# A change to a kernel

A Trainium2 kernel in raw Bass. Each change is traced through the code before it is run; then its result is given, and at the end why.

## The inputs

From the reference program:

~~~python
D_MODEL = 1024
BATCH = 1
SEQ = 512
DEPTH = 2
N_MEM = 256
HEAD_DIM = 64
ROPE_DIM = HEAD_DIM // 4
ROPE_THETA = 500000.0
RMS_EPS = 1e-6
N_TOK_HEADS = 12
N_MEM_HEADS = 4
MIX_WIDTH = (N_TOK_HEADS + N_MEM_HEADS) * HEAD_DIM
MEM_Q = N_MEM_HEADS * HEAD_DIM
D_FF = ((8 * D_MODEL // 3 + 255) // 256) * 256
Q_BLOCK = 128
DSA_KV_RANK = 128
DSA_NOPE = HEAD_DIM - ROPE_DIM
IDX_HEADS = 8
IDX_DIM = 64
DSA_TOPK_MAX = 256
DSA_COLS = [N_TOK_HEADS * HEAD_DIM, DSA_KV_RANK, ROPE_DIM,
            IDX_HEADS * IDX_DIM, IDX_DIM, IDX_HEADS, MEM_Q]
NSA_GROUPS = 2
NSA_HPG = N_TOK_HEADS // NSA_GROUPS
CMP_LEN = 32
CMP_STRIDE = 16
CMP_HIDDEN = 128
SLC_LEN = 64
SLC_TOP_MAX = 16
WIN = 512
NSA_Q_BLOCK = 64
FORCE_SCORE = 1e9
NSA_KV = NSA_GROUPS * HEAD_DIM
NSA_COLS = [N_TOK_HEADS * HEAD_DIM, NSA_KV, NSA_KV, NSA_KV, NSA_KV, NSA_KV, NSA_KV,
            N_TOK_HEADS * 3, MEM_Q]
N_A = (DEPTH + 1) // 2
N_B = DEPTH // 2
N_MIXERS = 2
N_GLA_LAYERS = (DEPTH + 1) // 2
def setup_inputs(seed=0):
    out = dict(first_inputs(seed))
    for name, value in second_inputs(seed + 1).items():
        if name != "x":
            out[name + "_2"] = value
    return out
def setup_inputs(seed=0):
    import zlib
    import numpy as np
    out = dict(_drawn_inputs(seed))
    spreads = {}
    factors = {'mem_norm': 8.0,
     'dsa_ckv_norm': 4.453,
     'nsa_cmp_pos_k': 64.0,
     'gla_b_gate_up_2': 8.0,
     'swa_sinks_2': 8.0,
     'ffn_norm': 3.913,
     'nsa_cmp_pos_v': 5.606,
     'nsa_cmp_k_w1': 4.038,
     'nsa_cmp_k_w2': 3.84}
    for name, (base, spread) in spreads.items():
        noise = np.random.default_rng([zlib.crc32(name.encode()), seed]).standard_normal(out[name].shape)
        drawn = base * np.exp(spread * noise) if base else spread * noise
        out[name] = __import__('jax').numpy.asarray(drawn.astype(out[name].dtype))
    for name, factor in factors.items():
        out[name] = (out[name] * factor).astype(out[name].dtype)
    return out
~~~

## The kernel

This version passes the check below. Parts that the changes do not touch are left out, as marked.

~~~python
from contextlib import ExitStack
import numpy as np
import concourse.bass as bass
from concourse import mybir
F32 = mybir.dt.float32
F32R = mybir.dt.float32r
BF16 = mybir.dt.bfloat16
I32 = mybir.dt.int32
ALU = mybir.AluOpType
ACT = mybir.ActivationFunctionType
AX = mybir.AxisListType
P = 128
SEQ, D, N_MEM, DEPTH = 512, 1024, 256, 2
KT = D // P
# ... lines 15 to 17 left out
RANK, IDX_HEADS, IDX_DIM, TOPK = 128, 8, 64, 128
# ... lines 19 to 23 left out
GLA_HEADS, GLA_CHUNK = 4, 64
N_CHUNK = SEQ // GLA_CHUNK
# ... lines 26 to 33 left out
GAINS = ["attn0", "attn1", "ffn0", "ffn1", "final", "mem0", "mem1", "mixpre0", "mixpre1", "mixpost0",
# ... lines 35 to 44 left out
def plan():
# ... lines 46 to 76 left out
    return [j for job in jobs for j in ([job, (inverse_of(job[0]), 0)] if job[0].startswith("sum.") and
                                        "mlppre" not in job[0] else [job])]
# ... lines 79 to 81 left out
for _n, (_name, _c) in enumerate(JOBS):
# ... lines 83 to 89 left out
for _late in ["inv.ffn0", "inv.attn1", "inv.ffn1", "inv.mixpre0", "inv.x"] + [f"goinv{h}" for h in range(4)]:
    INVERSES.insert(INVERSES.index("inv.mixpost0"), _late)
INVERSES.insert(INVERSES.index("inv.mixpost1"), "inv.mixpre1")
# ... lines 93 to 98 stand in the diff
FIRST = {
         "mlppre0": "mup00.0", "mixpre1": "sk", "mlppre1": "mup10.0"}
SUMS = ["attn0", "mem", "ffn0", "attn1", "ffn1", "final", "mixpost0", "mlppre0", "mlppost0",
        "mixpre1", "mixpost1", "mlppre1", "mlppost1"]
SUMMED = ["mixpost0", "mlppost0", "mixpost1", "mlppost1"]
UNITS = [("dsa", 48), ("mem0", 16), ("nsa0", 54), ("nsa1", 54), ("mem1", 16), ("swa0", 32), ("swa1", 32)]
UNIT0 = {n: sum(c for _, c in UNITS[:k]) for k, (n, _) in enumerate(UNITS)}
STAGED = {"dsa": 0, "mem0": 12, "nsa0": 16, "nsa1": 22, "mem1": 28, "swa0": 32, "swa1": 40}
# ... lines 107 to 125 left out
def attention_stream(eng, passes, begin, pair_of_heads):
    for n, (kind, pairs, pair) in enumerate(passes):
        per = PER_PAIR[kind]
        follow = passes[n + 1] if n + 1 < len(passes) else None
# ... lines 130 to 147 left out
def program(nc, A):
    with ExitStack() as ctx:
        def sb(name, shape, dt=F32, where=ctx):
            return where.enter_context(nc.sbuf_tensor(name, shape, dt))
        def sem(name):
            return ctx.enter_context(nc.semaphore(name))
# ... lines 154 to 245 left out
        with ExitStack() as s:
            sq_q = sb("sq_q", [P, KT, SEQ], where=s)
            sk = sb("sk", [P, SEQ], where=s)
# ... lines 249 to 256 left out
        with ExitStack() as s:
            m = sb("m", [P, KT, SEQ], where=s)
            with ExitStack() as s2:
                gained = sb("gained", [P, KT // 2, SEQ], where=s2)
# ... lines 261 to 264 left out
        h_hi = sb("h_hi", [P, KT, SEQ], F32R)
        h_lo = sb("h_lo", [P, KT, SEQ], F32R)
        tmp = sb("tmp", [P, 2, SEQ])
        sq = sb("sq", [P, 2, SEQ])
        sqacc = sb("sqacc", [P, SEQ])
# ... lines 270 to 274 left out
        ident = sb("ident", [P, P])
# ... lines 276 to 303 left out
        bank = [ctx.enter_context(nc.psum_tensor(f"bank{b}", [P, SEQ], F32)) for b in range(8)]
        score_bank, probT_bank, o_bank = bank[2:4] + bank[0:2], bank[4:6], bank[6:8]
# ... lines 306 to 309 left out
        def index_bank(n):
            return bank[2 + n % 6]
        late_sum_bank, late_inverse_bank = bank[6], bank[7]
        rstd_late = spare
        x_root_bank, gate_bank = bank[5], bank[2:5] + bank[6:7]
        def concat_of(n):
            return (cat_hi, cat_lo) if n < 2 else (h_hi, h_lo)
# ... lines 317 to 322 stand in the diff
        raw_loaded = [sem(f"raw_loaded{b}") for b in range(RAW)]
        hi_ready, lo_ready = sem("hi_ready"), sem("lo_ready")
# ... lines 325 to 333 left out
        gate_normed, silu_done, up_normed = sem("gate_normed"), sem("silu_done"), sem("up_normed")
        gain_made = sem("gain_made")
# ... lines 336 to 342 stand in the diff
        dsa_masked = sem("dsa_masked")
        q_staged, pos0_staged = sem("q_staged"), sem("pos0_staged")
# ... lines 345 to 365 left out
        def col(name, k=0):
            n = GAINS.index(name) * KT + k if name in GAINS else len(GAINS) * KT + EXTRA.index(name)
            return cols[:, n:n + 1]
# ... lines 369 to 377 left out
        def of(name):
            return bank[JOB[name] % 2]
# ... lines 380 to 447 left out
        def _(pool):
            def rest(t, per=0, i=0):
                pool.wait_ge(hi_ready, t + 1 + per * i)
                nc.gpsimd.tensor_tensor(w_lo[:, t % RING, :], w_raw[:, t % RAW, :],
                                        w_hi[:, t % RING, :].bitcast(F32), ALU.subtract).then_inc(lo_ready, 1)
# ... lines 453 to 463 left out
            def stage(hh, kind, pair, u, i):
                rows = slice(HD * hh, HD * hh + HD)
                before = STAGED[kind] + 2 * pair + hh + 2 * i
                if not isinstance(before, int) or before:
                    pool.wait_ge(q_staged, before)
                if kind.startswith("mem"):
                    wait_evacuated(pool, f"q{kind}.{pair}")
                    source, rstd = (qmem0, rstd_dsa) if kind == "mem0" else (qmem1, rstd_nsa)
                    nc.gpsimd.tensor_tensor(q_plain[rows, :], source[rows, pair, :], rstd[rows, :], ALU.mult).then_inc(q_staged, 1)
# ... lines 473 to 483 left out
            def add_sink(kind, pair, u, i):
                head, four = heads_before(kind, u), slice(slot_of(kind, u), slot_of(kind, u) + TT)
                pool.wait_ge(sink_ready, head + 1 + 2 * i)
                nc.gpsimd.tensor_tensor(oscale[:, four], psum_p[:, four], sinkexp[:, four], ALU.add).then_inc(sum_ready, 1)
            def pair_of_heads(per, at):
                for hh in range(2):
                    half = range(hh * per // 2, (hh + 1) * per // 2)
                    if at(0)[0].startswith("swa"):
                        add_sink(*at(half[0]))
                    if at(per):
# ... lines 494 to 518 stand in the diff
                tile = score[qt - 1][:, :]
                nc.gpsimd.memset(tile[:, 0:qt * P], 0.0).then_inc(idx_chain, 1)
                nc.gpsimd.tensor_copy(tile[:, qt * P:n], masks[:, P:2 * P]).then_inc(idx_chain, 1)
                pool.wait_ge(idx_chain, 2 * (qt - 1))
                for h in range(IDX_HEADS):
# ... lines 524 to 529 left out
                    nc.gpsimd.tensor_tensor(tile, tile, weighed[c % 2][:, 0:n], ALU.add).then_inc(idx_added, 1)
# ... lines 531 to 536 left out
            for passes, after, first, heads, names in ((STREAMS[0], "wo0.0", 2, 12, []),
                                                (STREAMS[1], "wo1.0", 14, 24, ["mlppre0", "mixpre1"]),
# ... lines 539 to 544 left out
                    attention_begin(at)
                    rests(end - 1, end)
                    pool.wait_ge(q_split, heads)
# ... lines 548 to 554 stand in the diff
                if per or n >= 2:
                    pe.wait_ge(evacuated[n % 2], n // 2 + per // 2 * i)
            def chunk_ready(t, per=0, i=0):
                pe.wait_ge(lo_ready, t + 1 + per * i)
            def three(out, w, xs, first, last, swap=False):
                (wh, wl), (xh, xl) = w, xs
                for n, (a, b) in enumerate(((wh, xh), (wh, xl), (wl, xh))):
                    if swap:
# ... lines 563 to 577 stand in the diff
                for k in range(KT):
                    normed(norm, k)
                    r = nc.tensor.matmul(out, slot(t, k)[0], xs[1][:, k, :], start=False, stop=k == KT - 1)
# ... lines 581 to 587 stand in the diff
                for k in range(0 if norm else KT):
                    if cat == "gla":
                        pe.wait_ge(go_split, k + 1)
                    elif cat:
# ... lines 592 to 598 stand in the diff
                t = CHUNK[name]
                assert t % RING < RING - 1
                bank_free(JOB[name])
                chunk_ready(t + 1)
                for n, a in enumerate(tiles):
                    for k in range(KT):
                        w = [part[:, t % RING:t % RING + 2, k * P:(k + 1) * P] for part in (w_hi, w_lo)]
                        xs = (hs[0][:, k, a * P:(a + 1) * P], hs[1][:, k, a * P:(a + 1) * P])
                        out = of(name)[:, n * 2 * P:(n + 1) * 2 * P].rearrange("p (c n) -> p c n", c=2)
                        r = three(out, w, xs, k == 0, k == KT - 1, swap=True)
                r.then_inc(*((chunks_used, 2) if chunks else (small_done, 1)))
            def to_tokens(name, tile):
                job = f"{name}T"
                bank_free(JOB[job])
# ... lines 613 to 616 left out
                for a in range(TT):
                    r = nc.tensor.transpose(of(job)[:, a * P:(a + 1) * P], tile[:, a * P:(a + 1) * P], ident[:, :])
                r.then_inc(small_done, 1)
# ... lines 620 to 627 stand in the diff
                        r = nc.tensor.matmul(of(job)[:, a:a + 1], src[:, a * P:(a + 1) * P], ones[:, 0:1],
# ... lines 629 to 636 stand in the diff
                return r
            def inverse_roots(job, n=SEQ):
                job = inverse_of(job)
                bank_free(JOB[job])
                pe.wait_ge(inverse_ready, INVERSES.index(job) + 1)
                spread(of(job), inv_root, n // P).then_inc(small_done, 1)
# ... lines 643 to 651 stand in the diff
                    r = nc.tensor.matmul(late_sum_bank[:, a:a + 1], sum_tile(name)[:, a * P:(a + 1) * P], ones[:, 0:1], start=True, stop=True)
                r.then_inc(late_sum, 1)
# ... lines 654 to 656 left out
            def rope(name):
                job = f"rope.{name}"
                bank_free(JOB[job])
                wait_evacuated(pe, name)
                nc.tensor.matmul(of(job)[:, :], perm[:, :], rope_tile(name)[0], start=True, stop=True).then_inc(small_done, 1)
# ... lines 662 to 755 left out
            def concat(prefix, kind, units):
                o_tok = output_of(kind)
                pe.wait_ge(o_done, 2 + units)
                for j in range(KT):
                    name = f"{prefix}.{j}"
                    if j >= 2:
                        filler(2, bank[2])
                    bank_free(JOB[name])
                    for a in range(TT):
                        r = nc.tensor.transpose(of(name)[:, a * P:(a + 1) * P], o_tok[:, a, j * P:(j + 1) * P], ident[:, :])
                    r.then_inc(small_done, 1)
            def up(prefix, tiles, norm):
                n0, t0 = JOB[f"{prefix}.0"], CHUNK[f"{prefix}.0"]
                def products(u, i=0):
                    bank_free(n0 + u, 4, i)
                    chunk_ready(t0 + u, 4, i)
                    out = bank[(n0 + u) % 2][:, :]
                    for k in range(KT):
# ... lines 774 to 780 stand in the diff
                    for u in range(4):
                        products(u, i)
            def up_late(prefix, tiles, norm):
                n0, t0 = JOB[f"{prefix}.0"], CHUNK[f"{prefix}.0"]
                def tile(u, i=0):
                    bank_free(n0 + u, 4, i)
                    chunk_ready(t0 + u, 4, i)
                    return bank[(n0 + u) % 2][:, :]
                def products(out, u, ks):
                    for k in ks:
                        r = three(out, slot(t0 + u, k), (h_hi[:, k, :], h_lo[:, k, :]), k == 0, k == KT - 1)
                    return r
                after_norm(tile(0), t0, (h_hi, h_lo), norm).then_inc(chunks_used, 1)
                sum_late(norm)
# ... lines 795 to 803 left out
            def down(prefix, hi, lo, tiles, per_tile, step, before):
                n0, t0 = JOB[f"{prefix}.0"], CHUNK[f"{prefix}.0"]
                with pe.Fori(0, KT // step) as i:
                    for j in range(step):
                        bank_free(n0 + j, step, i)
                        for c in range(per_tile):
# ... lines 810 to 812 left out
                            for k in range(ks_):
                                f = c * KT + k
                                if j == 0:
                                    pe.wait_ge(act_ready, before + f + 1)
# ... lines 817 to 1002 left out
            def gla_states(h):
# ... lines 1004 to 1006 left out
                last = N_CHUNK - 1
                if h:
                    pe.wait_ge(state_made, last * h)
                for n in range(last):
                    o = GLA_CHUNK * (n % 2)
                    if n >= 5:
                        pe.wait_ge(state_made, last * h + n - 4)
# ... lines 1014 to 1033 left out
            for stage, h in GLA_STAGES:
                if stage == "gate" and h == 5:
                    around("gg5", {4: lambda: gla_states(3)})
                elif stage == "gate":
                    column_tile(f"gg{h}")
# ... lines 1039 to 1044 left out
                elif stage == "sum":
                    gla_sum(h)
                elif stage == "norm":
                    pe.wait_ge(inverse_ready, INVERSES.index(f"goinv{h}") + 1)
                    if h:
                        pe.wait_ge(group_normed, 2 * h)
# ... lines 1051 to 1057 stand in the diff
                    column_tile("sq0")
                    to_tokens("sv", diag)
                    for j in range(1, KT):
                        column_tile(f"sq{j}")
# ... lines 1062 to 1068 left out
                for j in range(KT):
                    column_tile(f"mix{l}.{j}", (h_hi, h_lo) if l else (gla_hi, gla_lo), cat=None if j else "scat" if l else "gla")
                sum_squares(f"mixpost{l}")
                for half in range(2):
                    up(f"mup{l}{half}", HALF_FT, None if half else f"mlppre{l}")
                    if half:
# ... lines 1075 to 1080 stand in the diff
            def split(t, per=0, i=0):
                act.wait_ge(raw_loaded[t % RAW], 16 * (t // RAW + 1) + 16 * per // RAW * i)
                if per or t >= RING:
                    act.wait_ge(chunks_used, t - RING + 1 + per * i)
                nc.scalar.activation(w_hi[:, t % RING, :], w_raw[:, t % RAW, :], ACT.Copy).then_inc(hi_ready, 1)
# ... lines 1086 to 1094 left out
            def move(name, out, src=None, func=ACT.Copy, **how):
                product(name)
                nc.scalar.activation(out, of(name)[:, 0:SEQ] if src is None else src, func, **how).then_inc(evacuated[JOB[name] % 2], 1)
            def square(k, name, src, n=SEQ, ready=None, later=0):
                b = 9 * SUMS.index(name)
# ... lines 1100 to 1102 left out
            def deviation(job, n=SEQ, scale=1.0):
                if job[4:] in ROOTED:
                    wait_evacuated(act, job)
                    nc.scalar.activation(root[:, :], inv_root[:, :], ACT.Sqrt).then_inc(root_ready, 1)
# ... lines 1107 to 1118 stand in the diff
                wait_product(act, name)
                nc.scalar.activation(out, of(name)[:, 0:SEQ] if src is None else src, ACT.Copy, **how).then_inc(evacuated[JOB[name] % 2], 1)
            def root_late(name, n=TT):
# ... lines 1122 to 1128 left out
            def index_logits(qt, between):
# ... lines 1130 to 1137 left out
                for h in range(IDX_HEADS):
# ... lines 1139 to 1146 left out
                    nc.scalar.activation(weighed[n % 2][:, 0:n_], relu_l[:, n % 2, 0:n_], ACT.Identity,
                                         scale=widx[:, qt, h:h + 1]).then_inc(idx_weighed, 1)
            def round_queries(kind, j, tile):
                for part, hi, _ in both_heads(kind, j, tile):
                    nc.scalar.activation(hi, part, ACT.Copy).then_inc(q_rounded, 1)
            def round_keys(raw, hi):
                for part, _, to, _ in both_groups(raw, hi):
                    nc.scalar.activation(to, part, ACT.Copy).then_inc(k_rounded, 1)
            def exponentials(kind, pair, u, i):
# ... lines 1156 to 1164 left out
                nc.scalar.activation(prob[:, g % 2, 0:n], score_bank[bank_of(kind, u)][:, 0:n], ACT.Exp, bias=nmax[:, s4:s4 + 1],
                                     scale=1.0 if kind.startswith("mem") else -1.0, accum_out=psum_p[:, s4:s4 + 1]).then_inc(probs_ready, 1)
# ... lines 1167 to 1170 left out
            def move_transposed(kind, pair, u, i):
# ... lines 1172 to 1176 left out
                nc.scalar.activation(probT[:, g % 2, 0:n], probT_bank[g % 2][:, 0:n], ACT.Copy).then_inc(probT_ready[g % 2], 1)
# ... lines 1178 to 1189 left out
            def concat(prefix, n):
                hi, _ = concat_of(n)
                for j in range(KT):
                    name = f"{prefix}.{j}"
                    product(name)
                    nc.scalar.activation(hi[:, j, :], of(name)[:, :], ACT.Copy).then_inc(cat_rounded, 1)
            def loop(t0, steps, per, body):
# ... lines 1197 to 1201 left out
                if over:
                    last = steps - 1
# ... lines 1204 to 1228 left out
            def down(prefix, per_tile, step, name, src):
                t0, n0 = CHUNK[f"{prefix}.0"], JOB[f"{prefix}.0"]
                def body(i, ahead):
                    for j in range(step):
# ... lines 1233 to 1237 left out
                        if name in ("attn1", "final"):
                            scale = gains_at(name, j + step * i) if name == "attn1" else both_gains[:, bass.ds(j + step * i, 1)]
                            nc.scalar.activation(h_hi[:, bass.ds(step * i + j, 1), :].rearrange("p a n -> p (a n)"), tile, ACT.Identity,
                                                 scale=scale).then_inc(gain_rounded, 1)
                        nc.scalar.activation(sq[:, j % 2, :], tile, ACT.Square).then_inc(sq_done, 1)
                        if name == "final":
                            act.wait_ge(gained_sq_added, j + 1 + step * i)
                            nc.scalar.activation(tmp[:, j % 2, :], tile, ACT.Square,
                                                 scale=cols[:, bass.ds(GAINS.index("final") * KT + j + step * i, 1)]).then_inc(gained_sq_done, 1)
# ... lines 1247 to 1302 left out
            move_now("widxT", widx[:, :, :], of("widxT")[:, :].rearrange("p (a n) -> p a n", a=TT)[:, :, 96:96 + IDX_HEADS],
                     scale=IDX_HEADS ** -0.5 * IDX_DIM ** -0.5)
# ... lines 1305 to 1344 left out
            for l in range(DEPTH):
                if l == 1:
# ... lines 1347 to 1387 left out
                    def values(name, first):
                        product(name)
                        for n in range(2):
                            r = nc.scalar.activation(v_nsa[:, first + n, :], of(name)[:, n * 2 * P:(n + 1) * 2 * P], ACT.Identity,
                                                     scale=inv_root[:, first + n:first + n + 1])
# ... lines 1393 to 1422 left out
            def gate_exponentials(h):
# ... lines 1424 to 1426 left out
                nc.scalar.activation(g_ab[:, :], gate_bank[h][:, :], ACT.Abs, bias=col(f"gla_b{h}")).then_inc(g_absed, 1)
                act.wait_ge(g_absed, h + 1)
                nc.scalar.activation(g_ab[:, :], g_ab[:, :], ACT.Exp, scale=-1.0).then_inc(act_step, 1)
# ... lines 1430 to 1433 left out
                nc.scalar.activation(g_exp[:, :], g_cum[:, :], ACT.Exp, scale=1.0 / GATE_NORM).then_inc(g_exped, 1)
                nc.scalar.activation(g_inv[:, :], g_cum[:, :], ACT.Exp, scale=-1.0 / GATE_NORM).then_inc(g_exped, 1)
                act.wait_ge(g_diffed, h + 1)
                nc.scalar.activation(g_end[:, :], g_end[:, :], ACT.Exp, scale=1.0 / GATE_NORM).then_inc(g_exped, 1)
            def gla_values(h, part):
                name, first = f"gv{h}.{part}", 2 * (part == "b")
                product(name)
                for n in range(2):
                    r = nc.scalar.activation(gv[:, first + n, 2 * h * P:(2 * h + 2) * P], of(name)[:, n * 2 * P:(n + 1) * 2 * P], ACT.Identity,
                                             scale=mean_sq[:, first + n:first + n + 1])
# ... lines 1444 to 1455 left out
            for stage, h in GLA_STAGES:
# ... lines 1457 to 1463 left out
                elif stage == "outputs":
                    for j in range(2):
# ... lines 1466 to 1469 left out
                        nc.scalar.activation(g_o[j][:, h, :], of(name)[:, :], ACT.Copy).then_inc(act_step, 1)
# ... lines 1471 to 1473 left out
                elif stage == "split":
                    wait_product(act, "go3.1")
                    for j in range(2):
                        act.wait_ge(go_made, 2 * h + j + 1)
                        nc.scalar.activation(gla_hi[:, 2 * h + j, :], gsilu[:, 2 * h + j, :], ACT.Copy).then_inc(go_rounded, 1)
            for l in range(DEPTH):
# ... lines 1480 to 1498 left out
                for j in range(KT):
                    split_ahead(CHUNK[f"mix{l}.{j}"])
# ... lines 1501 to 1518 stand in the diff
        def _(dve):
            steps = [0]
# ... lines 1521 to 1526 left out
            def add_square(k, name, n=SEQ, per=0, i=0):
                b = SUMS.index(name)
# ... lines 1529 to 1531 left out
                nc.vector.tensor_tensor(acc, acc, square_of(name, k, n), ALU.add).then_inc(sq_added, 1)
            def roots_on_diagonal(job, n=SEQ):
                a = n // P
                if job[4:] in ROOTED:
                    wait_product(dve, job)
                    nc.vector.tensor_tensor(inv_root[:, :], of(job)[:, 0:TT], eps_out[:, :], ALU.add).then_inc(evacuated[JOB[job] % 2], 1)
                    dve.wait_ge(root_ready, ROOTED.index(job[4:]) + 1)
                wait_evacuated(dve, job)
# ... lines 1540 to 1549 left out
            def inverse(job, n=SEQ):
                roots_on_diagonal(job, n)
                wait_product(dve, inverse_of(job))
                return of(inverse_of(job))[:, 0:n]
            def release(job):
                dve.sem_inc(evacuated[JOB[inverse_of(job)] % 2], 1)
            def rope(name, tables=(rope_c, rope_s)):
# ... lines 1557 to 1562 left out
                if name in TURNED:
                    dve.wait_ge(turned, TURNED.index(name) + 1)
                    step(nc.vector.tensor_tensor(turned_bank(name)[:, :], turned_bank(name)[:, :], tables[1][:, :], ALU.mult))
                    nc.vector.tensor_tensor(out, t[:, 0, :], turned_bank(name)[:, :], ALU.add).then_inc(roped, 1)
                    return
                else:
                    job = f"rope.{name}"
                    wait_product(dve, job)
                    nc.vector.tensor_tensor(t[:, 1, :], of(job)[:, :], tables[1][:, :], ALU.mult).then_inc(evacuated[JOB[job] % 2], 1)
                    dve.wait_ge(dve_step, steps[0])
                    wait_evacuated(dve, job)
                nc.vector.tensor_tensor(out, t[:, 0, :], t[:, 1, :], ALU.add).then_inc(roped, 1)
# ... lines 1575 to 1586 left out
            def rest_of_queries(kind, j, tile):
                dve.wait_ge(q_rounded, 2 * (split_queries(kind)[2] + j) + 2)
                for part, hi, lo in both_heads(kind, j, tile):
                    nc.vector.tensor_tensor(lo, part, hi.bitcast(F32), ALU.subtract).then_inc(q_split, 1)
            def rest_of_keys(n, raw, hi, lo):
                dve.wait_ge(k_rounded, n + 1)
                nc.vector.tensor_tensor(lo, raw, hi.bitcast(F32), ALU.subtract).then_inc(k_split, 1)
            def rest_of_both(before, raw, hi, lo):
                dve.wait_ge(k_rounded, before + 4)
                for part, rounded, _, (to, g) in both_groups(raw, hi):
                    nc.vector.tensor_tensor(lo[to, g, :], part, rounded.bitcast(F32), ALU.subtract).then_inc(k_split, 1)
            def masked_minimum(src, mask, least, s4):
                dve.sem_inc(masking, 1)
                nc.vector.tensor_tensor_reduce(src, src, mask, -1.0, least, ALU.add, ALU.min, nmax[:, s4:s4 + 1]).then_inc(max_ready, 1)
# ... lines 1601 to 1758 left out
            def down(prefix, per_tile, step_, name, dst, add):
# ... lines 1760 to 1763 left out
                with dve.Fori(0, KT // step_) as i:
                    for j in range(step_):
# ... lines 1766 to 1770 left out
                        if name in ("attn1", "final"):
                            follow = "attn1" if name == "attn1" else "mixpre0"
                            scale = gains_at(name, j + step_ * i) if name == "attn1" else both_gains[:, bass.ds(j + step_ * i, 1)]
# ... lines 1774 to 1926 left out
            def gla_gate(h):
# ... lines 1928 to 1939 left out
                last = cum[:, :, GLA_CHUNK - 1:GLA_CHUNK].to_broadcast([P, N_CHUNK, GLA_CHUNK])
# ... lines 1941 to 1970 left out
            def gla_norm(h):
                dve.wait_ge(group_spread, h + 1)
                for j in range(2):
                    nc.vector.scalar_tensor_tensor(tmp[:, j, :], g_o[j][:, h, :], col(f"gla_n{j}"), group_root_bank[:, :], ALU.mult, ALU.mult).then_inc(
                        group_normed, 1)
                for j in range(2):
                    dve.wait_ge(group_normed, 2 * h + j + 1)
                    dve.wait_ge(g_silu, 2 * h + j + 1)
                    nc.vector.tensor_tensor(gsilu[:, 2 * h + j, :], tmp[:, j, :], gsilu[:, 2 * h + j, :], ALU.mult).then_inc(go_made, 1)
# ... lines 1980 to 1983 left out
            def gla_split(h):
                for j in range(2):
                    k = 2 * h + j
                    dve.wait_ge(go_rounded, k + 1)
                    nc.vector.tensor_tensor(gla_lo[:, k, :], gsilu[:, k, :], gla_hi[:, k, :].bitcast(F32), ALU.subtract).then_inc(go_split, 1)
# ... lines 1989 to 2001 left out
            for l in range(DEPTH):
                if l == 1:
# ... lines 2004 to 2007 left out
                    def projected(name, n, out, bias, *scale):
# ... lines 2009 to 2011 left out
                        nc.vector.tensor_scalar(out, out, bias, *(scale or [None]), *([ALU.add] + [ALU.mult] * len(scale))).then_inc(swa_biased, 1)
# ... lines 2013 to 2026 left out
                for j in range(KT):
# ... lines 2028 to 2031 left out
                    else:
                        ins = nc.vector.tensor_scalar(m[:, j, :], of(name)[:, :], col("swa_b_out", j), None, ALU.add)
                    ins.then_inc(evacuated[JOB[name] % 2], 1)
                    add_square(j, f"mixpost{l}")
                def add_normed(name):
                    follow = FOLLOWED.get(name)
# ... lines 2038 to 2063 stand in the diff
                    if half:
                        wait_product(dve, f"sum.mlppre{l}")
                        nc.vector.tensor_scalar(mean_sq[:, :], of(f"sum.mlppre{l}")[:, 0:TT], EPS, None, ALU.add).then_inc(
                            evacuated[JOB[f"sum.mlppre{l}"] % 2], 1)
                        wait_evacuated(dve, f"sum.mlppre{l}")
                        step(nc.vector.scalar_tensor_tensor(eps_out[:, :], mean_sq[:, :], EPS, mean_sq[:, :], ALU.mult, ALU.mult))
                    down(f"mdown{l}{half}", 2, 2, f"mlppost{l}" if half else f"mlppre{l}", m, half == 1)
                add_normed(f"mlppost{l}")
# ... lines 2072 to 2183 left out
~~~

## The check

Each version is built for the chip and then run in the instruction-level simulator with its race detector on. The run must end, and the outputs must be finite and agree with the reference within bounds. A version can fail by a data race, a semaphore race, a deadlock, NaN or inf, wrong values, a read of memory that it has not written, or a refusal by the build. The simulator fills memory that was never written with NaN and refuses most reads of bytes that still belong to an earlier tile. The race detector takes semaphore waits and drains, with what follows from them, as order. Queue order serves between TensorE's matmuls and transposes, except in the row-tile case below; on another engine it does not order a compute instruction's write after an earlier compute instruction's read, whatever the distance. It also counts as data races, when nothing orders them, two engines on one PSUM bank and 32-partition quadrant, reads included; two matmuls from different row tiles of one tiling mode into one bank and quadrant; and two Pool instructions in which different Q7 cores both read or both write the same 16 partitions, the cores being counted from each operand's start partition. A wait on an engine's compute instruction covers its earlier compute instructions. Most reads of SBUF or PSUM bytes last written under another tensor's name are refused, padding included.

## Change 1, to the kernel above

~~~diff
--- before.py
+++ after.py
@@ -93,6 +93,8 @@
 GAINED = ["attn0", "ffn0", "attn1", "ffn1", "mixpre0", "mlppre0", "mixpre1", "mlppre1"]
 AFTER_ADD = ["mlppre0", "mixpre1", "mlppre1"]
 FOLLOWED = {"mixpost0": "mlppre0", "mlppost0": "mixpre1", "mixpost1": "mlppre1"}
+POST_ORDER = [4, 5, 0, 1, 6, 7, 2, 3]
+BY_PE = KT // 2
 ROOTED = ["attn0", "mem", "ffn0", "attn1", "ffn1", "mixpre0", "mlppost0", "mixpre1", "mlppost1"]
 LATE = ["attn0", "mem", "ffn0", "attn1", "ffn1", "mixpre0", "mixpre1"]
 SPREAD = ["attn0", "ffn0", "attn1", "ffn1", "mixpre0", "x", "mixpre1"]
@@ -317,6 +319,10 @@
         def state_bank(n):
             return bank[2 + n % 5][:, 0:2 * P]
         group_root_bank = bank[7]
+        def x_bank(k):
+            return bank[2 + k][:, :]
+        def scaled_bank(k):
+            return bank[6 + k % 2][:, :]
         consts_in, mem_in, x_in = sem("consts_in"), sem("mem_in"), [sem(f"x_in{k}") for k in range(KT)]
         cols_in = sem("cols_in")
         cmp_in, gla_in = sem("cmp_in"), sem("gla_in")
@@ -336,7 +342,8 @@
         gain_rounded, gain_split = sem("gain_rounded"), [sem("gain_split_even"), sem("gain_split_odd")]
         gained_sq_done, gained_sq_added = sem("gained_sq_done"), sem("gained_sq_added")
         x_normed, m_scaled = sem("x_normed"), sem("m_scaled")
-        x_added = [sem("x_added_even"), sem("x_added_odd")]
+        x_added, x_summed, x_moved = sem("x_added"), sem("x_summed"), sem("x_moved")
+        post_split = [sem("post_split_vector"), sem("post_split_gpsimd")]
         ckv_normed, roped = sem("ckv_normed"), sem("roped")
         idx_ready, idx_relu, idx_weighed = sem("idx_ready"), sem("idx_relu"), sem("idx_weighed")
         idx_added, idx_chain, idx_summed = sem("idx_added"), sem("idx_chain"), sem("idx_summed")
@@ -494,25 +501,16 @@
                         kind, pair, u, i = at(half[-1])
                         pool.wait_ge(scores_ready, UNIT0[kind] + pair * per + u + 1 + per * i)
                         stage(hh, *at(per))
-            def add_normed(name):
-                b = SUMMED.index(name)
-                def rest_of_gained(k):
-                    pool.wait_ge(gain_made, KT // 2 * AFTER_ADD.index(FOLLOWED[name]) + k // 2 + 1)
-                    nc.gpsimd.tensor_tensor(h_lo[:, k, :], gained[:, k // 2, :], h_hi[:, k, :].bitcast(F32), ALU.subtract).then_inc(gain_split[1], 1)
-                for k in range(1, KT, 2):
-                    pool.wait_ge(m_scaled, KT * b + k + 1)
-                    nc.gpsimd.tensor_tensor(x[:, k, :], x[:, k, :], tmp[:, k % 2, :], ALU.add).then_inc(x_added[1], 1)
-                    if name in FOLLOWED and k >= 3:
-                        rest_of_gained(k - 2)
-                if name in FOLLOWED:
-                    rest_of_gained(KT - 1)
+            def rests_behind(name):
+                for k in range(BY_PE, KT):
+                    pool.wait_ge(gain_made, BY_PE * AFTER_ADD.index(name) + k - BY_PE + 1)
+                    nc.gpsimd.tensor_tensor(h_lo[:, k, :], gained[:, k - BY_PE, :], h_hi[:, k, :].bitcast(F32), ALU.subtract).then_inc(post_split[1], 1)
             def norms(start, names):
                 for name in names:
                     end = CHUNK[FIRST[name]] + AHEAD
                     rests(start, end)
                     start = end
-                    if name in SUMS[1:] and SUMS[SUMS.index(name) - 1] in SUMMED:
-                        add_normed(SUMS[SUMS.index(name) - 1])
+                    rests_behind(name)
                 return start
             def index_scores(qt, between):
                 n = (qt + 1) * P
@@ -548,7 +546,6 @@
                 attention_stream(pool, passes, first_pair_then_all, pair_of_heads)
                 start = norms(start, names)
             rests(start, N_CHUNKS)
-            add_normed("mlppost1")
         @block.tensor
         def _(pe):
             def bank_free(n, per=0, i=0):
@@ -563,15 +560,35 @@
                         a, b = b, a
                     r = nc.tensor.matmul(out, a, b, start=first and n == 0, stop=last and n == 2)
                 return r
-            POST_FILL = {0: 16, 1: 2, 2: 10, 4: 10, 6: 10}
             def filler(n, out):
                 for _ in range(n):
                     nc.tensor.matmul(out[:, 0:3 * P], ident_b[:, :], masks_b[:, :], start=True, stop=True)
-            def after_norm(out, t, xs, norm, fill={}):
+            def after_post(out, t, norm):
+                post = SUMMED[AFTER_ADD.index(norm)]
+                filler(9, out)
+                for n, k in enumerate(POST_ORDER):
+                    wh, wl = slot(t, k)
+                    if n in (2, 6):
+                        for a in POST_ORDER[n:n + 2]:
+                            add_scaled(post, a)
+                    rounded(norm, POST_ORDER.index(k))
+                    nc.tensor.matmul(out, wh, h_hi[:, k, :], start=n == 0, stop=False)
+                    nc.tensor.matmul(out, wl, h_hi[:, k, :], start=False, stop=False)
+                for k in (*range(BY_PE, KT), *range(BY_PE)):
+                    by = int(k >= BY_PE)
+                    pe.wait_ge(post_split[by], BY_PE * AFTER_ADD.index(norm) + k % BY_PE + 1)
+                    r = nc.tensor.matmul(out, slot(t, k)[0], h_lo[:, k, :], start=False, stop=k == BY_PE - 1)
+                return r
+            def begin_sum(post, k):
+                b = SUMMED.index(post)
+                pe.wait_ge(*((x_moved, BY_PE * b) if b else (x_normed, KT)))
+                nc.tensor.matmul(x_bank(k), ident[:, :], x[:, k, :], start=True, stop=False)
+            def add_scaled(post, k):
+                pe.wait_ge(m_scaled, KT * SUMMED.index(post) + POST_ORDER.index(k) + 1)
+                nc.tensor.matmul(x_bank(k), ident[:, :], tmp[:, k % 2, :], start=False, stop=True).then_inc(x_summed, 1)
+            def after_norm(out, t, xs, norm):
                 for k in range(KT):
                     wh, wl = slot(t, k)
-                    if k in fill:
-                        filler(fill[k], bank[4])
                     rounded(norm, k)
                     nc.tensor.matmul(out, wh, xs[0][:, k, :], start=k == 0, stop=False)
                     nc.tensor.matmul(out, wl, xs[0][:, k, :], start=False, stop=False)
@@ -581,7 +598,7 @@
                 return r
             def slot(t, k, width=P):
                 return (w_hi[:, t % RING, k * P:k * P + width], w_lo[:, t % RING, k * P:k * P + width])
-            def column_tile(name, hs=(h_hi, h_lo), n=SEQ, last=True, norm=None, cat=None, fill={}):
+            def column_tile(name, hs=(h_hi, h_lo), n=SEQ, last=True, norm=None, cat=None):
                 t = CHUNK[name]
                 bank_free(JOB[name])
                 chunk_ready(t)
@@ -592,7 +609,7 @@
                         wait_evacuated(pe, f"{cat}.{k}")
                     r = three(of(name)[:, 0:n], slot(t, k), (hs[0][:, k, :], hs[1][:, k, :]), k == 0, last and k == KT - 1)
                 if norm:
-                    r = after_norm(of(name)[:, 0:n], t, hs, norm, fill)
+                    r = after_post(of(name)[:, :], t, norm) if norm in AFTER_ADD else after_norm(of(name)[:, 0:n], t, hs, norm)
                 if last:
                     r.then_inc(chunks_used, 1)
             def token_tiles(name, chunks, tiles, hs=(h_hi, h_lo)):
@@ -620,8 +637,9 @@
             def rounded(name, k):
                 pe.wait_ge(gain_rounded, KT * GAINED.index(name) + k + 1)
             def normed(name, k):
-                pe.wait_ge(gain_split[k % 2], KT // 2 * GAINED.index(name) + k // 2 + 1)
-            def sum_of(job, sources, n=SEQ, inverse=True, fill=0):
+                before = sum(n not in AFTER_ADD for n in GAINED[:GAINED.index(name)])
+                pe.wait_ge(gain_split[k % 2], KT // 2 * before + k // 2 + 1)
+            def sum_of(job, sources, n=SEQ, inverse=True):
                 bank_free(JOB[job])
                 for a in range(n // P):
                     for c, src in enumerate(sources):
@@ -629,8 +647,9 @@
                                              start=c == 0, stop=c == len(sources) - 1)
                 r.then_inc(small_done, 1)
                 if inverse:
-                    filler(fill, bank[4])
+                    begin_sum(job[4:], 2)
                     inverse_roots(job, n)
+                    begin_sum(job[4:], 3)
             def spread(out, by_token, tiles=TT):
                 for a in range(tiles):
                     r = nc.tensor.matmul(out[:, a * P:(a + 1) * P], by_token[:, a:a + 1].to_broadcast([P, P]), ident[:, :], start=True, stop=True)
@@ -643,9 +662,11 @@
             def sum_squares(name, n=SEQ):
                 post = name in SUMMED
                 if post:
-                    filler(11, bank[4])
+                    for k in range(2):
+                        begin_sum(name, k)
+                    filler(2, x_bank(2))
                 pe.wait_ge(sq_added, 9 * SUMS.index(name) + 9)
-                sum_of(f"sum.{name}", [sqacc], n, post, 3)
+                sum_of(f"sum.{name}", [sqacc], n, post)
             def sum_late(name, tiles=TT):
                 pe.wait_ge(sq_added, 9 * (SUMS.index(name) + 1))
                 for a in range(tiles):
@@ -774,7 +795,7 @@
                         r = three(out, slot(t0 + u, k), (h_hi[:, k, :], h_lo[:, k, :]), k == 0, k == KT - 1)
                     r.then_inc(chunks_used, 1)
                 if norm:
-                    column_tile(f"{prefix}.0", norm=norm, fill=POST_FILL)
+                    column_tile(f"{prefix}.0", norm=norm)
                     for u in range(1, 4):
                         products(u)
                 with pe.Fori(1 if norm else 0, tiles // 4) as i:
@@ -1051,7 +1072,7 @@
                     spread(group_root_bank, inv_root).then_inc(group_spread, 1)
             for l in range(DEPTH):
                 if l == 1:
-                    column_tile("sk", norm="mixpre1", fill=POST_FILL)
+                    column_tile("sk", norm="mixpre1")
                     column_tile("sv")
                     sum_late("mixpre1")
                     inverse_late("mixpre1")
@@ -1075,6 +1096,8 @@
                         sum_squares(f"mlppre{l}")
                     down(f"mdown{l}{half}", mact_hi, mact_lo, HALF_FT, 2, 2, 2 * FT + HALF_FT * (2 * l + half))
                 sum_squares(f"mlppost{l}")
+            for k in range(BY_PE):
+                add_scaled("mlppost1", k)
         @block.scalar
         def _(act):
             following = [0]
@@ -1107,12 +1130,26 @@
                     return
                 product(job)
                 nc.scalar.activation(root[:, 0:n // P], of(job)[:, 0:n // P], ACT.Sqrt, scale=scale, bias=eps[:, 0:1]).then_inc(evacuated[JOB[job] % 2], 1)
-            def round_gained(name, added):
-                for k in range(KT):
-                    act.wait_ge(x_added[k % 2], added + k // 2 + 1)
-                    nc.scalar.activation(h_hi[:, k, :], x[:, k, :], ACT.Identity, scale=col(name, k)).then_inc(gain_rounded, 1)
-                    if k % 2:
-                        nc.scalar.activation(gained[:, k // 2, :], x[:, k, :], ACT.Identity, scale=col(name, k)).then_inc(gain_made, 1)
+            def round_gained(name):
+                b = AFTER_ADD.index(name)
+                def rounded(k):
+                    act.wait_ge(*((x_summed, BY_PE * b + k + 1) if k < BY_PE else (x_added, BY_PE * b + k - BY_PE + 1)))
+                    nc.scalar.activation(h_hi[:, k, :], x_bank(k) if k < BY_PE else x[:, k, :], ACT.Identity, scale=col(name, k)).then_inc(gain_rounded, 1)
+                def gain(k):
+                    nc.scalar.activation(gained[:, k - BY_PE, :], x[:, k, :], ACT.Identity, scale=col(name, k)).then_inc(gain_made, 1)
+                for n in (0, 4):
+                    for k in POST_ORDER[n:n + 2]:
+                        rounded(k)
+                    for k in POST_ORDER[n:n + 2]:
+                        gain(k)
+                    for k in POST_ORDER[n + 2:n + 4]:
+                        rounded(k)
+                for k in range(BY_PE):
+                    act.wait_ge(post_split[0], BY_PE * b + k + 1)
+                    move_x(k)
+                act.wait_ge(x_moved, BY_PE * (b + 1))
+            def move_x(k):
+                nc.scalar.activation(x[:, k, :], x_bank(k), ACT.Copy).then_inc(x_moved, 1)
             def call(func):
                 nc.scalar.activation(nmax[:, 8:9], eps[:, 0:1], func)
             def move_now(name, out, src=None, **how):
@@ -1501,18 +1538,24 @@
                     wait_evacuated(act, f"mix{l}.{j}")
                     square(j, f"mixpost{l}", m[:, j, :])
                 deviation(f"sum.mixpost{l}")
-                round_gained(f"mlppre{l}", KT * l)
+                round_gained(f"mlppre{l}")
                 for half in range(2):
                     up_relu(l, half)
                     down(f"mdown{l}{half}", 2, 2, *((f"mlppost{l}", m) if half else (f"mlppre{l}", x)))
                 deviation(f"sum.mlppost{l}")
                 if l == 0:
-                    round_gained("mixpre1", KT // 2)
+                    round_gained("mixpre1")
                     for k in range(KT):
                         square(k, "mixpre1", x[:, k, :])
                 else:
-                    for k in range(KT):
-                        act.wait_ge(x_added[k % 2], KT * l + KT // 2 + k // 2 + 1)
+                    b = SUMMED.index("mlppost1")
+                    for k in POST_ORDER:
+                        if k < BY_PE:
+                            act.wait_ge(x_summed, BY_PE * b + k + 1)
+                            move_x(k)
+                            act.wait_ge(x_moved, BY_PE * b + k + 1)
+                        else:
+                            act.wait_ge(x_added, BY_PE * b + k - BY_PE + 1)
                         act.dma_start(A["out"][k], x[:, k, :]).then_inc(stored, 16)
             act.wait_ge(stored, 16 * KT)
         @block.vector
@@ -2038,26 +2081,28 @@
                     rstd = inverse(f"sum.{name}")
                     b = SUMMED.index(name)
                     def scaled(k):
-                        if b or k >= 2:
-                            dve.wait_ge(x_added[k % 2], KT // 2 * b + k // 2)
-                        nc.vector.scalar_tensor_tensor(tmp[:, k % 2, :], m[:, k, :], col(name, k), rstd, ALU.mult, ALU.mult).then_inc(m_scaled, 1)
-                    def rest_of_gained(k):
-                        dve.wait_ge(gain_rounded, KT * GAINED.index(follow) + k + 1)
-                        nc.vector.scalar_tensor_tensor(h_lo[:, k, :], x[:, k, :], col(follow, k), h_hi[:, k, :].bitcast(F32),
-                                                       ALU.mult, ALU.subtract).then_inc(gain_split[0], 1)
-                    scaled(0)
-                    for k in range(0, KT, 2):
-                        scaled(k + 1)
-                        dve.wait_ge(m_scaled, KT * b + k + 1)
-                        nc.vector.tensor_tensor(x[:, k, :], x[:, k, :], tmp[:, 0, :], ALU.add).then_inc(x_added[0], 1)
-                        if k + 2 < KT:
-                            scaled(k + 2)
-                        if follow and k:
-                            rest_of_gained(k - 2)
+                        if k < BY_PE and (b or k >= 2):
+                            dve.wait_ge(x_summed, BY_PE * b + max(k - 1, 0))
+                        if k >= BY_PE and (b or k >= 6):
+                            dve.wait_ge(x_added, BY_PE * b + max(k - 5, 0))
+                        to = tmp[:, k % 2, :] if k < BY_PE else scaled_bank(k)
+                        nc.vector.scalar_tensor_tensor(to, m[:, k, :], col(name, k), rstd, ALU.mult, ALU.mult).then_inc(m_scaled, 1)
+                    def added(k):
+                        dve.wait_ge(m_scaled, KT * b + POST_ORDER.index(k) + 1)
+                        nc.vector.tensor_tensor(x[:, k, :], x[:, k, :], scaled_bank(k), ALU.add).then_inc(x_added, 1)
+                    for n in (0, 4):
+                        for k in POST_ORDER[n:n + 2]:
+                            scaled(k)
+                        for k in POST_ORDER[n:n + 2]:
+                            added(k)
+                        for k in POST_ORDER[n + 2:n + 4]:
+                            scaled(k)
                     dve.wait_ge(m_scaled, KT * (b + 1))
                     release(f"sum.{name}")
-                    if follow:
-                        rest_of_gained(KT - 2)
+                    for k in range(BY_PE if follow else 0):
+                        dve.wait_ge(gain_rounded, KT * GAINED.index(follow) + POST_ORDER.index(k) + 1)
+                        nc.vector.scalar_tensor_tensor(h_lo[:, k, :], x_bank(k), col(follow, k), h_hi[:, k, :].bitcast(F32),
+                                                       ALU.mult, ALU.subtract).then_inc(post_split[0], 1)
                 add_normed(f"mixpost{l}")
                 for half in range(2):
                     up_relu(l, half)
~~~

### Trace

1. Hunks in order.
- Constants `POST_ORDER = [4,5,0,1,6,7,2,3]` and `BY_PE = 4`.
- `x_bank(k)` is banks 2..5; `scaled_bank(k)` is banks 6 and 7.
- Semaphores: `x_added` becomes one, `x_summed`, `x_moved` and two `post_split` are new.
- Pool: `add_normed` goes; `rests_behind` writes `h_lo[:, 4..7]`.
- PE: `after_post`, `begin_sum`, `add_scaled`; fill arguments go; `normed` is recounted; `sum_of` and `sum_squares` start the sums; four `add_scaled` at the end.
- ACT: `round_gained(name)`, `move_x`, and a new store loop.
- DVE: `scaled`, `added` and the rest into `h_lo[:, 0..3]`.

2. Can the order lists disagree? DVE raises `m_scaled` for 4,5,0,1,6,7,2,3, which is `POST_ORDER`. PE waits `KT*b + POST_ORDER.index(k) + 1`: k=0 needs 8b+3, k=3 needs 8b+8. ACT raises `gain_rounded` in its two rounds as 4,5,0,1 then 6,7,2,3. PE calls `rounded(norm, POST_ORDER.index(k))`, DVE uses the same index. The counts agree. `AFTER_ADD` index 0,1,2 pairs with `SUMMED` index 0,1,2, so `b` on both sides is the same number.

3. Is there a cycle? For b=0, DVE does scaled 4,5, added 4,5 (`x_added` 2), scaled 0,1 (`m_scaled` 4), scaled 6,7, added 6,7, then scaled 2 waits `x_summed >= 1`. PE takes tiles 4 and 5 after ACT's first two roundings, then at n=2 does `add_scaled` 0 and 1. That lets DVE do 2 and 3. At n=6 PE does `add_scaled` 2 and 3. ACT's `rounded(0)` waits `x_summed >= 1`, issued by PE before PE waits for `gain_rounded` 3. No cycle.

4. ACT now depends on PE having reached `column_tile`, which waits `chunk_ready(t)`. Does that chunk need ACT's later work? Pool's `rests(start, end)` with `end = CHUNK[FIRST[name]] + AHEAD` precedes `rests_behind(name)`, and ACT calls `split_ahead(CHUNK[...])` through the mix tiles before `round_gained`. The body of `split_ahead` is left out; its name and Pool's bound put chunk t ahead of the norm. No stall is visible.

5. Slots of `tmp`: k=0 and 1 wait `x_summed >= 4b`, k=2 waits 4b+1 and k=3 waits 4b+2. These cover the matmul reads of tiles 0 and 1. For `scaled_bank`: k=4,5 wait `x_added >= 4b`, k=6 waits 4b+1, k=7 waits 4b+2, so DVE's own reads are done before it overwrites. At b=0 the first writes of banks 6 and 7 follow `gla_norm`, whose reads are covered by DVE's waits on `group_normed` and `go_rounded`.

6. Two engines in banks 2..5? PE starts tile k with `start=True, stop=False` and finishes it in `add_scaled`. ACT's `rounded(k)` waits `x_summed >= 4b+k+1`. DVE reads `x_bank(k)` only after the matching `gain_rounded`, and by then ACT is in another bank; ACT comes back in `move_x` after `post_split[0] >= 4b+k+1`. PE's next `begin_sum` waits `x_moved >= 4b`: 4, 8, 12 for b=1,2,3. The chain is complete.

7. What used these banks earlier? At b=0 the mix products wait `go_split`, after the gate and state results were consumed; `x_root_bank` (bank 5) is covered by `x_normed >= KT`. At b=2 `concat` waits `o_done`, which follows all score and probability reads. After b=1, `late_sum_bank` (bank 6) is written only once `sq_added` counts DVE work behind its `added` reads. Nothing collides.

8. Accumulation: the Trainium skill's page on PSUM says a first matmul clears written bits over its whole bank and quadrants. The four sums have four separate banks, while `inverse_roots` and the column tile write bank 0 or 1. `filler(2, x_bank(2))` comes before `begin_sum(..., 2)`, which restarts bank 4. `filler(9, out)` writes the tile's own bank after `bank_free`, and the first real matmul has `start=n == 0`.

9. Operand legality: `scaled` reads `m` from SBUF and `rstd` from PSUM, one PSUM tensor. `added` reads `x` and one bank. The rest reads `x_bank(k)` and SBUF `h_hi`. The skill's PSUM page allows one PSUM tensor input and 4-byte writes, so all three pass. Pool touches only `gained`, `h_hi`, `h_lo`. The identity matmuls use fp32 `ident` against `x` and `tmp`, as `spread` does with `ident`.

10. Is `x` right afterwards? `move_x` writes tiles 0..3 after PE's read (`x_summed`), and ACT waits `x_moved` before squaring `x`. Tiles 4..7 are written by DVE, with ACT behind `x_added`. At the end PE's four `add_scaled("mlppost1", k)` raise `x_summed` to 16; DVE's `scaled(2)` needs 13. The store waits `x_moved >= 12+k+1` or `x_added >= 12+k-3`. Right for all eight tiles.

11. `h_lo`: Pool waits `gain_made >= 4i+k-3`, and ACT's gain follows its rounding of that tile. PE waits both `post_split` semaphores over all eight tiles, so later tiles and `sv` need nothing more. `stop` falls on k=3, the last product. `gain_split` is no longer raised for the three later norms, and `normed` subtracts them: for the first five names the count is unchanged.

12. `release` follows `m_scaled >= 8(b+1)`, so `rstd` is no longer read when PE gets the bank.

13. `sum_of` with `inverse=True` now calls `begin_sum(job[4:], 2)`, and `SUMMED.index` would raise for any other name. The visible caller passes `post`, true only for `SUMMED`. Other callers, if any, are in left-out lines; the multi-source loop hints at one. The printed lines show no failure.

14. Weighing: no fault is found. The riskiest access is PE writing banks 2..5 again in `begin_sum` while ACT and DVE read them, closed by `pe.wait_ge(*((x_moved, BY_PE * b) if b else (x_normed, KT)))`. What remains is an unseen `sum_of` caller or an unseen user of the bank list. A pass is expected.

Verdict before the run: it passes the check (chance of passing: 75 in 100).

### Result

The version passed the check. It also gave the right result on a Trainium2 chip.

## Why change 1 passed

A near version failed with a data race:

~~~text
PsumBankConflict: PSUM bank conflict (core 0): Activation READ(bank2) and the earlier DVE READ(bank2) both use PSUM bank 2, partitions 0-31, and nothing orders them: the earlier instruction is DVE instruction #1520 and engine Activation is only synchronized with DVE instructions through #1519.
[cut]
~~~

From that version to this one:

~~~diff
--- before.py
+++ after.py
@@ -1146,4 +1146,5 @@
                         rounded(k)
                 for k in range(BY_PE):
+                    act.wait_ge(post_split[0], BY_PE * b + k + 1)
                     move_x(k)
                 act.wait_ge(x_moved, BY_PE * (b + 1))
~~~

The delicate place is banks 2 to 5, where `x_bank(k)` serves three engines. DVE reads it for the rest, `nc.vector.scalar_tensor_tensor(h_lo[:, k, :], x_bank(k), ...)`, after the matching `gain_rounded`. ACT, having rounded the tile, reads the same bank again in `move_x(k)`. Both are reads, yet the check counts two engines on one bank and quadrant as a race, reads included. The Trainium skill's page on PSUM states the same rule and reports wrong data for colliding reads.

`act.wait_ge(post_split[0], BY_PE * b + k + 1)` keeps them apart: DVE raises `post_split[0]` on the rest of tile k, so `move_x(k)` follows it. The near version differs only by lacking that line. Its message names an Activation read and an earlier DVE read of bank 2, with ACT synchronized only through #1519 while DVE's read is #1520. Bank 2 is `x_bank(0)`, so the pair is likely `move_x(0)` and DVE's rest for k = 0. Without the line, ACT's other waits, on `x_summed` and `x_added`, reach only DVE work from before the rests.

The return to PE for b = 1 and 3 is closed by `begin_sum`, which waits for `x_moved` at 4 and 12.

The trace in hindsight. The forecast was right. Step 6 decided it: it put ACT's return in `move_x` "after `post_split[0] >= 4b+k+1`", the very wait that the near version lacks. Step 14 ranked PE's rewriting of banks 2 to 5 as the riskiest access; the near run shows the ACT and DVE reads breaking once their line is gone, while the loss of the `x_moved` wait is not run. Step 4 rested on the left-out body of `split_ahead`, step 7 partly on left-out readers of the earlier banks, and step 13 on unseen callers of `sum_of`. The clean build and run settle these three doubts for the check, and the chip gave the right result.

To carry over. When a change lets several engines use one PSUM bank, list every access to it, reads included, and find for each neighbouring pair on different engines the wait that orders them. A second read by an engine that already read the bank must itself be ordered after the other engine's read in between.
